# A change to a kernel

A Trainium2 kernel in raw Bass. Each change is traced through the code before it is run; then its result is given, and at the end why.

## The inputs

From the reference program:

~~~python
D_MODEL = 1024
BATCH = 1
SEQ = 256
DEPTH = 1
N_META = 16
GDN_HEADS = 8
GDN_DK = 128
GDN_DV = 128
CONV_WIDTH = 4
CHUNK = 64
ATT_HEADS = 8
ATT_KV_HEADS = 2
ATT_HD = 128
ATT_GROUP = ATT_HEADS // ATT_KV_HEADS
IDX_HEADS = 8
IDX_HD = 64
TOPK_MAX = 256
Q_BLOCK = 128
ROPE_THETA = 10000.0
D_FF = 4 * D_MODEL
EPS = 1e-6
GDN_QK_W = GDN_HEADS * GDN_DK
GDN_V_W = GDN_HEADS * GDN_DV
ATT_Q_W = ATT_HEADS * ATT_HD
ATT_KV_W = ATT_KV_HEADS * ATT_HD
SPLITS = (GDN_QK_W, GDN_QK_W, GDN_V_W, GDN_V_W, GDN_HEADS, GDN_HEADS,
          ATT_Q_W, ATT_KV_W, ATT_KV_W, IDX_HEADS * IDX_HD, IDX_HD, IDX_HEADS,
          D_MODEL, D_MODEL)
N_IN = sum(SPLITS)
DEPTH_2 = 2
HEAD_DIM = 64
MIX_HEADS = 12
MIX_WIDTH = MIX_HEADS * HEAD_DIM
MEM_HEADS = 4
MEM_WIDTH = MEM_HEADS * HEAD_DIM
MEM_LEN = 256
CONV_WIDTH_2 = 3
ROPE_DIM = HEAD_DIM // 4
ROPE_THETA_2 = 500000.0
MOBA_BLOCK = 256
MOBA_TOPK = 3
MOBA_Q_CHUNK = 16
D_FF_2 = 2816
N_EXPERTS = 8
TOP_K = 2
LN_EPS = 1e-5
def setup_inputs(seed=0):
    out = dict(first_inputs(seed))
    for name, value in second_inputs(seed + 1).items():
        if name != "x":
            out[name + "_2"] = value
    return out
def setup_inputs(seed=0):
    import zlib
    import numpy as np
    out = dict(_drawn_inputs(seed))
    spreads = {}
    factors = {'post_mlp_norm': 2.806}
    for name, (base, spread) in spreads.items():
        noise = np.random.default_rng([zlib.crc32(name.encode()), seed]).standard_normal(out[name].shape)
        drawn = base * np.exp(spread * noise) if base else spread * noise
        out[name] = jnp.asarray(drawn.astype(out[name].dtype))
    for name, factor in factors.items():
        out[name] = (out[name] * factor).astype(out[name].dtype)
    return out
~~~

## The kernel

This version passes the check below. Parts that the changes do not touch are left out, as marked.

~~~python
from contextlib import ExitStack
import numpy as np
import concourse.bass as bass
from concourse import mybir
F32 = mybir.dt.float32
F32R = mybir.dt.float32r
I32 = mybir.dt.int32
U32 = mybir.dt.uint32
ALU = mybir.AluOpType
ACT = mybir.ActivationFunctionType
AX = mybir.AxisListType.X
P = 128
NM = 16
SEQ = 256
# ... lines 15 to 84 left out
        self.now, self.passed, self.cast, self.last, self.tallied = None, {}, {}, None, None
    def stage(self, name):
        self.now = f"{self.name}_{name}"
    def did(self, *events):
        n = self.counts.total[self.now] = self.counts.total.get(self.now, 0) + 1
        self.last = (self.now, n)
        for ev in events:
            self.counts.value[ev] = (self.now, n)
        return self.sem(self.now), 1
# ... lines 94 to 100 left out
    def wait_ge(self, *events):
        for ev in events:
            name, n = self.counts.value.get(ev, (None, 0)) if isinstance(self.e, Idle) else self.counts.value[ev]
            if n > self.passed.get(name, 0):
                self.passed[name] = n
                self.e.wait_ge(self.sem(name), n)
# ... lines 107 to 113 left out
        self.turn, self.held, self.at, self.kept = 0, {}, {}, []
    def take(self, q, *key, keep=False):
        b = self.turn
        while b in self.kept:
            b = (b + 1) % len(self.banks)
        if keep:
            self.kept.append(b)
        self.turn = (b + 1) % len(self.banks)
        if b in self.held:
            q.wait_ge(*self.read.get(self.held[b], {}))
        self.held[b] = key
        self.at[key] = b
        return self.banks[b]
# ... lines 127 to 130 left out
    def drop(self, key, *events):
        for ev in events:
            self.read.setdefault(key, {})[ev] = True
class Pair:
    def __init__(self, hi, lo):
        self.hi, self.lo = hi, lo
class Weights:
    def __init__(self, tag):
        self.tag, self.blocks, self.at, self.slot, self.before = tag, [], {}, [], []
    def add(self, name, parts, shape):
        self.at[name] = len(self.blocks)
        self.blocks.append((parts, shape))
# ... lines 143 to 149 left out
def program(nc, A, cst, out):
    off, ncst = layout()
    ctx = ExitStack()
    with ctx:
# ... lines 154 to 171 left out
        bank = [ctx.enter_context(nc.psum_tensor(f"bank{i}", [P, 512], F32)) for i in range(8)]
        counts = Counts()
        plays, banks = emit(A, cst, out, sem, counts, off, arena, arena_r, ring, ring_r, hi_ring, C, vec, sm, posi, ix, flag, bank)
# ... lines 175 to 197 left out
def emit(A, cst, out, sem, counts, off, arena, arena_r, ring, ring_r, hi_ring, C, vec, sm, posi, ix, flag, bank):
# ... lines 199 to 224 left out
    B = Banks([b[:, :] for b in bank])
# ... lines 226 to 228 left out
    def source(w, k0, nk, c0, gw):
        return w[k0 * P:(k0 + nk) * P, c0:c0 + gw].rearrange("(k p) n -> p k n", p=P)
    def whole(v):
        return v
    W, WO = Weights("w"), Weights("o")
    win = A["w_in"][0]
# ... lines 235 to 245 stand in the diff
            up, down = A["w_gu_moe_2"][0, x], A["w_down_moe_2"][0, x]
            for j, (c0, n, nk) in enumerate(UPS):
                for side in range(2):
                    for k0 in range(0, 8, nk):
# ... lines 250 to 255 left out
    W.add(("ik", 0), [(lambda v: v[:, :, 0:64], source(win, 0, 8, C_IN["ik"], 64)),
                      (lambda v: v[:, :, 64:128], source(win, 0, 8, C_IN["ik"], 64))], (8, P))
    weigh("ak", win, C_IN["ak"], 256)
    weigh("av", win, C_IN["av"], 256)
    for name in ("aq", "gate_a", "gate_b"):
# ... lines 261 to 286 stand in the diff
    W.place(first_expert, NRAW, [NRAW, NRAW + 1] + [(first_expert + j) % NRAW for j in range(NRAW)])
    WO.place(0, NRAW, list(range(NBIG)))
    def halves(i, of):
        k, n = of.blocks[i][1]
        a, b = of.slot[i] * BLK, (i % NHI) * BLK
        return Pair(shaped(hi_ring[:, b:b + k * n], (k, n)), shaped(ring_r[:, a:a + k * n], (k, n)))
    def sp_blocks(q, of):
        for i, (parts, (k, n)) in enumerate(of.blocks):
            a = of.slot[i] * BLK
            slot = shaped(ring[:, a:a + k * n], (k, n))
            if of.before[i] is not None:
                q.wait_ge(("used", of.tag, of.before[i]))
# ... lines 299 to 303 left out
    def act_high(q, upto, of=None):
        of = of or W
        for i in range(q.cast.get(of.tag, 0), min(upto, len(of.blocks) - 1) + 1):
            m = int(np.prod(of.blocks[i][1]))
            a, b = of.slot[i] * BLK, (i % NHI) * BLK
            q.wait_ge(("in", of.tag, i))
            if i >= NHI:
                q.wait_ge(("used", of.tag, i - NHI))
            q.e.copy(hi_ring[:, b:b + m], ring[:, a:a + m]).then_inc(*q.did(("hi", of.tag, i)))
            q.cast[of.tag] = i + 1
    POOL_LOW = [W.at["aq", r] for r in range(1, 4)]
    def dve_low(q, upto, of=None):
        of = of or W
        for i in range(q.cast.get(of.tag, 0), min(upto, len(of.blocks) - 1) + 1):
            m = int(np.prod(of.blocks[i][1]))
            a, b = of.slot[i] * BLK, (i % NHI) * BLK
            q.cast[of.tag] = i + 1
            if of is W and i in POOL_LOW:
                continue
            q.wait_ge(("hi", of.tag, i))
            q.e.tensor_tensor(ring_r[:, a:a + m], ring[:, a:a + m], hi_ring[:, b:b + m].bitcast(F32), ALU.subtract).then_inc(*q.did(("lo", of.tag, i)))
# ... lines 325 to 328 left out
        q.e.tensor_tensor(ring_r[:, a:a + m], ring[:, a:a + m], hi_ring[:, b:b + m].bitcast(F32), ALU.subtract).then_inc(*q.did(("lo", W.tag, i)))
    def mm3(q, ps, a, b, first, last):
        q.e.matmul(ps, a[0], b[0], start=first, stop=False)
        q.e.matmul(ps, a[0], b[1], start=False, stop=False)
        return q.e.matmul(ps, a[1], b[0], start=False, stop=last)
    def pe_tiles(q, name, g, tile, x, x0, n, ready, j0=None):
# ... lines 335 to 337 left out
        for m in range(many):
# ... lines 339 to 341 left out
            for k in range(8):
                q.wait_ge(*ready(k))
                t = mm3(q, ps[:, 0:n], (w.hi[:, k, m * P:(m + 1) * P], w.lo[:, k, m * P:(m + 1) * P]),
                        (x.hi[:, k, x0:x0 + n], x.lo[:, k, x0:x0 + n]), k == 0, k == 7)
            t.then_inc(*q.did(("ps", tile, j), *([("used", W.tag, i)] if m == many - 1 else [])))
            yield j
    def pe_linear(q, name, g, tile, x, x0, n, ready, after=None):
# ... lines 349 to 351 left out
    def pe_opening(q, parts, x, x0, n, ready):
# ... lines 353 to 358 left out
                tiles.append((B.take(q, tile, 2 * g + m), w, m, [("ps", tile, 2 * g + m)] + ([("used", W.tag, i)] if m else [])))
        for k in range(8):
            q.wait_ge(*ready(k))
            for ps, w, m, ends in tiles:
                t = mm3(q, ps[:, 0:n], (w.hi[:, k, m * P:(m + 1) * P], w.lo[:, k, m * P:(m + 1) * P]),
# ... lines 364 to 389 stand in the diff
        q.wait_ge(("lo", W.tag, i))
        ps = B.take(q, tile, 2 * g + c)
        for k in range(8):
            q.wait_ge(*ready(k))
            t = mm3(q, ps[:, 0:256], (x.hi[:, k, c * P:(c + 1) * P], x.lo[:, k, c * P:(c + 1) * P]), (w.hi[:, k, :], w.lo[:, k, :]), k == 0, k == 7)
        t.then_inc(*q.did(("ps", tile, 2 * g + c), *([("used", W.tag, i)] if c else [])))
    def act_root_ahead(q):
        q.e.activation(idle1, one1, ACT.Sqrt).then_inc(*q.did())
# ... lines 398 to 414 left out
    for key, n in VECTORS:
# ... lines 416 to 425 left out
    blocks, first_blocks = at(19456, 16, 16), at(19712, 16, 16)
# ... lines 427 to 448 left out
    mg, xin2 = pair_at(13056, 8, SEQ), at(17152, 2, 1024)
    mix, n2, mix_gain = at(6528, 2, 1024), at(8576, 2, 1024), at(19200, 1024)
    mix_junk, x2_junk, qx2 = at(10624, 256), at(10880, 512), [at(11648 + SEQ * j, SEQ) for j in range(4)]
    mix_sq, x2_sq, r_mix, r_x2 = at(12672, 2, 4), at(12680, 2, 2), at(12684, 2), at(12686, 2)
    u_, dn = pair_at(2048, 32, SEQ), at(18432, 2, 1024)
    ut = [at(20480 + SEQ * j, SEQ) for j in range(4)]
    dn_gain, dn_junk, dn_sq, r_dn = at(22016, 1024), at(21504, 256), at(23040, 2, 4), at(23048, 2)
    xr, xv = at(0, 2, 1024), at(2048, 2, 1024)
# ... lines 457 to 463 left out
    mix2 = pair_at(6656, 8, SEQ)
# ... lines 465 to 472 left out
    gg = pair_at(6656, 22, SEQ)
# ... lines 474 to 488 left out
    alpha = float(4 ** 0.25)
# ... lines 490 to 509 left out
        ps = B.take(q, "small", 0, keep=True)
# ... lines 511 to 545 left out
        q.e.scalar_tensor_tensor(out=squares[1], in0=xin[:, 1, :], scalar=1.0, in1=xin[:, 1, :], op0=ALU.mult, op1=ALU.mult, accum_out=ss[:, 1:2]).then_inc(*q.did(("sums", 1)))
# ... lines 547 to 557 left out
        q.e.tensor_tensor(wsmall.lo, wsm, wsmall.hi.bitcast(F32), ALU.subtract).then_inc(*q.did(("lo", "small")))
# ... lines 559 to 580 left out
        ps = B.take(q, "rep")
# ... lines 582 to 584 left out
        ps = B.take(q, "cum")
# ... lines 586 to 618 left out
            q.e.tensor_tensor(aT[0:n, 8 * c:8 * c + 8], ps[0:n, 8:16], dtb[0:n, :], ALU.add).then_inc(*q.did(("at", c)))
# ... lines 620 to 673 left out
        ps = B.take(q, "decay", g[0])
# ... lines 675 to 678 left out
        ps, gl = B("decay", g[0]), slice(g[0], g[-1] + 1)
# ... lines 680 to 686 left out
        ps = B("decay", g[0])
# ... lines 688 to 702 left out
        ps = B.take(q, "beta", g[0])
# ... lines 704 to 712 left out
        dst, w0, c0 = chan[name]
# ... lines 714 to 720 left out
        dst, _, c0 = chan[name]
# ... lines 722 to 724 left out
        dst, w0, c0 = chan[name]
# ... lines 726 to 770 left out
        ps = B.take(q, "kT", g[0])
# ... lines 772 to 774 left out
        ps = B.take(q, "kk", g[0])
# ... lines 776 to 785 left out
            q.e.scalar_tensor_tensor(out=AT[:, m, :], in0=B("kk", g[0])[:, x * P:(x + 1) * P], scalar=rk[:, m:m + 1], in1=AT[:, m, :], op0=ALU.mult, op1=ALU.mult).then_inc(*q.did(("AT", g[0])))
# ... lines 787 to 793 left out
        ps = B.take(q, "vT", g[0])
# ... lines 795 to 804 left out
        ps = B.take(q, "qk", g[0])
# ... lines 806 to 960 left out
        q.e.tensor_tensor(blocks, blocks, first_blocks, ALU.add).then_inc(*q.did(("blocks",)))
# ... lines 962 to 990 left out
        ps = B.take(q, "D0", g[0])
# ... lines 992 to 1003 left out
        ps = B.take(q, "my", b)
# ... lines 1005 to 1011 left out
        ps = B.take(q, "mDT", b)
# ... lines 1013 to 1037 left out
        ps = B.take(q, "vn16")
# ... lines 1039 to 1092 left out
        ps = B.take(q, "y", i)
# ... lines 1094 to 1099 left out
        ps = B.take(q, "DT", i)
# ... lines 1101 to 1268 left out
        ps = B.take(q, "osum")
# ... lines 1270 to 1299 left out
        two = slice(2 * r, 2 * r + 2)
# ... lines 1301 to 1303 left out
        ps = B.take(q, "rope", *tile)
        q.wait_ge(*events)
        q.e.matmul(ps[:, 0:n], rot, d, start=True, stop=True).then_inc(*q.did(("ps", "rope", *tile)))
    def pool_rope(q, tile, d, cosn):
        q.wait_ge(("ps", "rope", *tile))
# ... lines 1309 to 1311 left out
        q.wait_ge(("ps", "rope", *tile), *free)
# ... lines 1313 to 1326 left out
        for c, (k0, n) in enumerate(((0, NM), (NM, P), (NM + P, P))):
# ... lines 1328 to 1357 left out
    def act_raw(q, name, j, dst, scale=1.0):
# ... lines 1359 to 1377 left out
        for c, (k0, n) in enumerate(((0, NM), (NM, P), (NM + P, P))):
# ... lines 1379 to 1392 left out
        nk = NM + P * (qt + 1)
# ... lines 1394 to 1570 left out
        for name, dst in GATED:
# ... lines 1572 to 1575 left out
        for name, dst in GATED:
# ... lines 1577 to 1586 left out
        for name, dst in GATED:
# ... lines 1588 to 1591 left out
    def act_sigmoids(q):
        for name, dst in GATED:
            q.wait_ge((name, 7))
            q.e.activation(dst, dst, ACT.Sigmoid).then_inc(*q.did(("sig", name)))
# ... lines 1596 to 1633 left out
    def sp_x_again(q):
        q.wait_all("dsa")
        q.e.dma_start(xin2, A["x"][0].rearrange("(a p) d -> p a d", p=P)).then_inc(*q.landed("in_x2", ("in", "x2")))
        sp_gain(q, "wo", "post_mix_norm", mix_gain)
    def act_keep(q, name, j, dst):
        q.wait_ge(("ps", name, j))
        q.e.copy(dst[:, j, :], B(name, j)[:, 0:SEQ]).then_inc(*q.did((name, j)))
        B.drop((name, j), (name, j))
    def dve_keep(q, name, j, dst):
        q.wait_ge(("ps", name, j))
        q.e.tensor_copy(dst[:, j, :], B(name, j)[:, 0:SEQ]).then_inc(*q.did((name, j)))
        B.drop((name, j), (name, j))
    def sp_memory(q):
        q.wait_ge(("ps", "wa", 7))
        q.e.dma_start(memin, A["mem_2"][0].rearrange("(a p) d -> p a d", p=P)).then_inc(*q.landed("in_mem", ("in", "mem")))
# ... lines 1649 to 1666 left out
    def dve_memory(q, layer):
        for c in range(2):
# ... lines 1669 to 1697 stand in the diff
            for hf in range(2):
# ... lines 1699 to 1709 left out
    def dve_weighed(q, ln, bufs, ks, gain, offset=None):
        for k in list(ks) + [ks[-1] + 1]:
# ... lines 1712 to 1721 left out
            if k - 1 in ks:
# ... lines 1723 to 1730 stand in the diff
        q.e.activation(root[:, c:c + 1], root[:, c:c + 1], ACT.Sqrt, bias=eps6, scale=1.0 / 1024).then_inc(*q.did(("rowroot", name, c)))
# ... lines 1732 to 1739 stand in the diff
        q.wait_ge(("rowroot", name, c))
        q.e.reciprocal(root[:, c:c + 1], root[:, c:c + 1]).then_inc(*q.did(("rowinv", name, c)))
        q.wait_ge(("rowinv", name, c))
    def dve_rows_normed(q, name, c, src, sums, root, more, event):
        dve_row_sum(q, name, c, sums, root)
        dve_row_inverse(q, name, c, root)
        q.wait_ge(("rowg", name, 3, c))
        for hf in range(2):
            part = slice(512 * hf, 512 * hf + 512)
            q.e.scalar_tensor_tensor(out=xr[:, c, part], in0=src[:, c, part], scalar=root[:, c:c + 1], in1=more[:, c, part], op0=ALU.mult, op1=ALU.add).then_inc(*q.did((*event, c, hf)))
    def sp_gain(q, name, key, dst):
# ... lines 1751 to 1760 stand in the diff
        pe_memory(q, 0, "v")
        pe_norm(q, "x2", n2)
        pe_memory(q, 1, "k")
# ... lines 1764 to 1782 stand in the diff
                q.e.activation(x2_junk, xr[:, c, 512 * hf:512 * hf + 512], ACT.Square, accum_out=x2_sq[:, c, hf:hf + 1]).then_inc(*q.did(("x2sq", c, hf)))
# ... lines 1784 to 1788 left out
        act_high(q, W.at[("mv", 1), 0])
        act_weighed(q, "x2", qx2, range(8))
# ... lines 1791 to 1809 stand in the diff
        for c in range(2):
            dve_row_inverse(q, "x2", c, r_x2)
            for hf in range(2):
                part = slice(512 * hf, 512 * hf + 512)
                q.e.tensor_scalar(n2[:, c, part], xr[:, c, part], r_x2[:, c:c + 1], None, ALU.mult).then_inc(*q.did(("z", "x2", c, hf)))
# ... lines 1815 to 1820 left out
    def pool_mix(q):
# ... lines 1822 to 1824 left out
        q.mark("mix")
# ... lines 1826 to 1832 stand in the diff
        for r in range(16):
            act_high(q, W.at["mlp_up", r] + 2)
            if r == 0:
                q.wait_all("mix")
            for j in (2 * r, 2 * r + 1):
# ... lines 1838 to 1841 left out
                B.drop(("mlp_up", j), ("relu", j))
# ... lines 1843 to 1861 stand in the diff
    def dve_mlp(q):
        for r in range(16):
            dve_low(q, W.at["mlp_up", r] + 2)
            for j in (2 * r, 2 * r + 1):
                q.wait_ge(("relu", j))
                q.e.tensor_tensor(ut[j % 4], ut[j % 4], ut[j % 4], ALU.mult).then_inc(*q.did(("usq", j)))
# ... lines 1868 to 1887 stand in the diff
        q.mark("mlp")
    def pool_mlp(q):
        q.mark("mlp")
    def dve_angles(q):
# ... lines 1892 to 1899 left out
        for big in (4096.0, 1.0):
            rest, parts = two_pi * big, []
            for bits in (8, 8):
                sc = 2.0 ** (bits - 1 - np.floor(np.log2(rest)))
                part = float(np.floor(rest * sc) / sc)
# ... lines 1905 to 1913 left out
            for part in parts:
                q.wait_ge(("ang", n[0]))
                q.e.scalar_tensor_tensor(out=ang, in0=kf, scalar=-part, in1=ang, op0=ALU.mult, op1=ALU.add).then_inc(*step())
# ... lines 1917 to 1923 left out
    def act_norm_roots(q, ln):
        act_root_ahead(q)
        for c in range(2):
            q.wait_ge(("mv", ln, c), ("eps",))
# ... lines 1928 to 1936 stand in the diff
        q.wait_ge(("moments", ln, 3, c))
# ... lines 1938 to 1940 left out
        q.wait_ge(("inv", ln, c))
# ... lines 1942 to 1951 stand in the diff
        q.e.tensor_tensor(xr[:, c, :], xv[:, c, :], gains[:, 0, :], ALU.mult).then_inc(*q.did(("y0", ln, c)))
        yield
        q.wait_ge(("y0", ln, c))
        q.e.tensor_tensor(xr[:, c, :], xr[:, c, :], gains[:, 1, :], ALU.add).then_inc(*q.did(("y", ln, c)))
# ... lines 1956 to 1959 left out
    def sp_gains(q, ln, names, li, *free):
        q.wait_ge(*free)
        for y, key in enumerate(names):
            r = vrows[key] + 8 * li
            q.e.dma_start(gains[:, y, :], A["vectors"][r:r + 8, :].rearrange("a (o b) -> o (a b)", o=1).to_broadcast([P, 1024])).then_inc(*q.landed("in_gains", ("in", "gains", ln)))
# ... lines 1965 to 2015 left out
    def act_pairs(q, H):
        nm, N = H.name, len(H.items)
        for i in range(N + 6):
            if i < N:
# ... lines 2020 to 2024 left out
                for e in range(2):
                    part = slice(e * nj * P, (e + 1) * nj * P)
                    q.e.activation(pb[:, part], ps[:, part], ACT.Exp, bias=H.top[i % 4][:, e:e + 1]).then_inc(*q.did(("exp", nm, i)))
# ... lines 2028 to 2040 left out
    def dve_pairs(q, H):
        nm, N = H.name, len(H.items)
        for i in range(N + 6):
            if i < N:
# ... lines 2045 to 2047 left out
                if u["causal"]:
                    last = ps[:, :, (nj - 1) * P:nj * P]
                    q.e.tensor_tensor(last, last, bc(cc("CB", P, 2 * P), 2), ALU.add).then_inc(*q.did(("masked", nm, i)))
# ... lines 2051 to 2066 left out
            if 0 <= i - 5 < N and (i - 5) % 2:
                u, qt = H.get(i - 5)[0:2]
                n, k, part = (i - 5) // 2, u["k2"], slice(qt * P, (qt + 1) * P)
# ... lines 2070 to 2075 left out
    def finish(pairs):
        for _ in pairs:
            pass
    def paired(nm, k):
        return [("mix2", nm, k - k % 2, qt) for qt in range(2)]
# ... lines 2081 to 2083 left out
    mem0 = Pairs("mem0", memory_pairs(0), 17452)
    def x3(k):
        return [("x", "x3", k - k % 2)]
    def pe_layer0(q):
        pe_opening(q, [("uc", r, "uc") for r in range(2)], X, 0, SEQ, x3)
        pe_linear(q, "uc", 2, "uc", X, 0, SEQ, x3)
        for r in range(3):
            pe_linear(q, "uh", r, "uh", X, 0, SEQ, x3)
        pe_linear(q, ("qm", 0), 0, ("qm", 0), X, 0, SEQ, x3)
# ... lines 2093 to 2099 stand in the diff
        act_raw(q, name, j, dst[:, j, :], 0.125)
    def act_layer0(q):
# ... lines 2102 to 2111 left out
        pairs = act_pairs(q, mem0)
        for r in range(3):
            act_high(q, W.at["ub", r] + 2)
# ... lines 2115 to 2122 stand in the diff
    def dve_layer0(q):
        for r in range(3):
            dve_low(q, W.at["uc", r] + 2)
# ... lines 2126 to 2141 left out
        for r in range(3):
            dve_low(q, W.at["ub", r] + 2)
            for j in (2 * r, 2 * r + 1):
                q.wait_ge(("ps", "ub", j), ("ztap", j, 2))
                q.e.tensor_tensor(uc[:, j, :], B("ub", j)[:, 0:SEQ], uc[:, j, :], ALU.mult).then_inc(*q.did(("ub", j)))
                B.drop(("ub", j), ("ub", j))
                if j:
# ... lines 2149 to 2157 stand in the diff
        q.wait_all("mlp")
        q.e.memset(zp[:, :, 0:2], 0.0).then_inc(*q.did(("zp0",)))
        q.mark("layer0")
    def pe_dense(q):
        pe_opening(q, [("dg", 0, "dg"), ("du", 0, "du")], X, 0, SEQ, lambda k: [("x", "a0", k)])
# ... lines 2163 to 2169 stand in the diff
        for j in range(11):
            act_high(q, W.at["dg", j] + 2)
            if j == 0:
                q.wait_all("layer0")
            for f in (2 * j, 2 * j + 1):
                q.wait_ge(("ps", "dg", f))
                if f >= 4:
                    q.wait_ge(("gg", f - 4))
                q.e.activation(gtmp[f % 4], B("dg", f)[:, 0:SEQ], ACT.Silu).then_inc(*q.did(("dsilu", f)))
                B.drop(("dg", f), ("dsilu", f))
# ... lines 2180 to 2188 stand in the diff
    def dve_dense(q):
        rest = dve_both_weighed(q, "a0")
        for j in range(11):
            dve_low(q, W.at["dg", j] + 2)
            dve_low(q, W.at["du", j] + 2)
            for f in (2 * j, 2 * j + 1):
# ... lines 2195 to 2197 left out
                if f:
                    dve_split(q, gg.hi[:, f - 1, :], gg.lo[:, f - 1, :], gtmp[(f - 1) % 4], ("gghi", f - 1), ("gg", f - 1))
# ... lines 2200 to 2209 stand in the diff
        q.mark("dense")
    ROPE_K = [(("kx", j), kx[:, j, :]) for j in range(6)]
    ROPE_Q = [(("qx", j), qx[:, j, :]) for j in range(6)]
    moba = Pairs("moba", memory_pairs(1) + [
# ... lines 2214 to 2217 left out
    def pe_layer1(q):
# ... lines 2219 to 2230 left out
        pe_linear(q, ("qm", 1), 0, ("qm", 1), X, 0, SEQ, xb0)
        q.mark("tokens")
# ... lines 2233 to 2239 stand in the diff
        for r in range(3):
            act_high(q, W.at["kx", r] + 2)
# ... lines 2242 to 2251 left out
                act_scaled(q, "qx", j, qx)
        act_high(q, W.at[("qm", 1), 0] + 2)
# ... lines 2254 to 2261 stand in the diff
            q.e.activation(yT[:, k, :], turned_part("a1", k), ACT.Identity, bias=vcol("ln1_b_2", 8 + k), scale=vcol("ln1_g_2", 8 + k)).then_inc(*q.did(("yT", "a1", k)))
            B.drop(("turned", "a1", k - k % 2), ("yT", "a1", k))
# ... lines 2264 to 2271 left out
    def dve_layer1(q):
# ... lines 2273 to 2293 left out
        dve_low(q, W.at[("qm", 1), 0] + 2)
        next(rest)
# ... lines 2296 to 2304 stand in the diff
    def pool_layer1(q):
# ... lines 2306 to 2315 left out
    def pe_router(q):
        q.wait_ge(("in", "router"))
        two = [B.take(q, "logits", c) for c in range(2)]
# ... lines 2319 to 2331 left out
        ps = B.take(q, "count")
        q.e.matmul(ps[:, 0:8], ones, sel[:, 0, :], start=True, stop=False)
        q.e.matmul(ps[:, 0:8], ones, sel[:, 1, :], start=False, stop=True).then_inc(*q.did(("ps", "count")))
    def act_router(q):
# ... lines 2336 to 2340 left out
        for c in range(2):
            q.e.activation(acc[:, c, :], xr[:, c, :], ACT.Copy, scale=alpha).then_inc(*q.did(("acc", "w", c, 0, -1), ("acc", "w", c, 1, -1)))
# ... lines 2343 to 2448 left out
        ps = R.banks.take(q, R.tag, "turn", x, f)
# ... lines 2450 to 2459 left out
    def pe_up(q, R, x):
        y0 = P * (x % 2)
        for j, (c0, n, nk) in enumerate(UPS):
            for side in range(2):
                ps = R.banks.take(q, R.tag, "up", x, j, side)
                for k0 in range(0, 8, nk):
# ... lines 2466 to 2471 left out
                    ends = [("ps", R.tag, "up", x, j, side), ("upped", R.tag, x)] if k == 7 else []
# ... lines 2473 to 2476 left out
        for j, (c0, n, nk) in enumerate(UPS):
# ... lines 2478 to 2487 left out
        for j, (c0, n, nk) in enumerate(UPS):
# ... lines 2489 to 2497 left out
        ps = [R.banks.take(q, R.tag, "down", x, hf) for hf in range(2)]
# ... lines 2499 to 2519 left out
        for hf in range(2):
# ... lines 2521 to 2527 left out
        for hf in range(2):
# ... lines 2529 to 2613 left out
        for y, key in enumerate(("ln2_g_2", "ln2_b_2")):
# ... lines 2615 to 2623 left out
    def dve_last(q):
# ... lines 2625 to 2631 left out
        for c in range(2):
# ... lines 2633 to 2635 left out
            for hf in range(2):
                part = slice(512 * hf, 512 * hf + 512)
                q.e.scalar_tensor_tensor(out=fin[:, c, part], in0=fin[:, c, part], scalar=lss[:, c:c + 1], in1=last_gb[:, 1, part], op0=ALU.mult, op1=ALU.add).then_inc(*q.did(("fin", c, hf)))
    def sp_last(q):
        for c in range(2):
            for hf in range(2):
                part = slice(512 * hf, 512 * hf + 512)
# ... lines 2643 to 2774 left out
    def sp(e):
        q = Engine(e, "sp", counts, sem)
        sp_first(q)
        for i in sp_blocks(q, W):
# ... lines 2779 to 2786 left out
            elif i == W.at["mlp_up", 2] + NRAW:
                q.wait_ge(("end", "mix", "pe"))
                sp_gain(q, "mlp_dn", "post_mlp_norm", dn_gain)
            elif i == W.at["uc", 0] + NRAW:
# ... lines 2791 to 2797 stand in the diff
        sp_beside(q)
# ... lines 2799 to 2827 left out
~~~

## The check

Each version is built for the chip and then run in the instruction-level simulator with its race detector on. The run must end, and the outputs must be finite and agree with the reference within bounds. A version can fail by a data race, a semaphore race, a deadlock, NaN or inf, wrong values, a read of memory that it has not written, or a refusal by the build. The simulator fills memory that was never written with NaN and refuses most reads of bytes that still belong to an earlier tile. The race detector takes semaphore waits and drains, with what follows from them, as order. Queue order serves between TensorE's matmuls and transposes, except in the row-tile case below; on another engine it does not order a compute instruction's write after an earlier compute instruction's read, whatever the distance. It also counts as data races, when nothing orders them, two engines on one PSUM bank and 32-partition quadrant, reads included; two matmuls from different row tiles of one tiling mode into one bank and quadrant; and two Pool instructions in which different Q7 cores both read or both write the same 16 partitions, the cores being counted from each operand's start partition. A wait on an engine's compute instruction covers its earlier compute instructions. Most reads of SBUF or PSUM bytes last written under another tensor's name are refused, padding included.

## Change 1, to the kernel above

~~~diff
--- before.py
+++ after.py
@@ -235,11 +235,11 @@
     def weigh(name, w, c0, ncols):
         for g in range(ncols // 256):
             W.add((name, g), [(whole, source(w, 0, 8, c0 + 256 * g, 256))], (8, 256))
-    def weigh_deep(name, w, KT):
-        for g in range(4):
-            for kb in range(0, KT, 8):
-                nk = min(8, KT - kb)
-                W.add((name, g, kb), [(whole, source(w, kb, nk, 256 * g, 256))], (nk, 256))
+    def weigh_rows(name, w, KT):
+        for hf in range(2):
+            for k0 in range(0, KT, 4):
+                nk = min(4, KT - k0)
+                W.add((name, hf, k0), [(whole, source(w, k0, nk, 512 * hf, 512))], (nk, 512))
     UPS = [(512 * j, 512, 4) for j in range(5)] + [(2560, 256, 8)]
     def weigh_experts(of):
         for x in range(8):
@@ -261,26 +261,26 @@
         weigh(name, win, C_IN[name], 1024)
     weigh("wa", A["w_branch_gdn"][0], 0, 1024)
     weigh("wb", A["w_branch_dsa"][0], 0, 1024)
-    weigh("wo", A["w_out"][0], 0, 1024)
+    weigh_rows("wo", A["w_out"][0], 8)
     for layer in range(2):
         weigh(("mk", layer), A["w_mem_kv_2"][layer], 0, 256)
         weigh(("mv", layer), A["w_mem_kv_2"][layer], 256, 256)
     weigh("mlp_up", A["w_up"][0], 0, 4096)
-    weigh_deep("mlp_dn", A["w_down"][0], 32)
+    weigh_rows("mlp_dn", A["w_down"][0], 32)
     weigh("uc", A["w_in_a_2"][0], 768, 768)
     weigh("uh", A["w_in_a_2"][0], 1536, 768)
     weigh(("qm", 0), A["w_in_a_2"][0], 2304, 256)
     weigh("ub", A["w_in_a_2"][0], 0, 768)
-    weigh(("o", 0), A["w_o_2"][0], 0, 1024)
+    weigh_rows(("o", 0), A["w_o_2"][0], 8)
     for j in range(11):
         W.add(("dg", j), [(whole, source(A["w_gu_dense_2"][0], 0, 8, 256 * j, 256))], (8, 256))
         W.add(("du", j), [(whole, source(A["w_gu_dense_2"][0], 0, 8, 2816 + 256 * j, 256))], (8, 256))
-    weigh_deep("dd", A["w_down_dense_2"][0], 22)
+    weigh_rows("dd", A["w_down_dense_2"][0], 22)
     weigh("kx", A["w_kv_shared_2"], 0, 768)
     weigh("vx", A["w_kv_shared_2"], 768, 768)
     weigh("qx", A["w_q_b_2"][0], 0, 768)
     weigh(("qm", 1), A["w_q_b_2"][0], 768, 256)
-    weigh(("o", 1), A["w_o_2"][1], 0, 1024)
+    weigh_rows(("o", 1), A["w_o_2"][1], 8)
     first_expert = len(W.blocks)
     weigh_experts(W)
     weigh_experts(WO)
@@ -364,26 +364,6 @@
                         (x.hi[:, k, x0:x0 + n], x.lo[:, k, x0:x0 + n]), k == 0, k == 7)
                 if k == 7:
                     t.then_inc(*q.did(*ends))
-    def pe_deep(q, name, KT, tile, x, ready, after):
-        for g in range(4):
-            ps = [B.take(q, tile, 2 * g + m) for m in range(2)]
-            for kb in range(0, KT, 8):
-                i = W.at[name, g, kb]
-                w = halves(i, W)
-                nk = W.blocks[i][1][0]
-                q.wait_ge(("lo", W.tag, i))
-                for m in range(2):
-                    for k in range(nk):
-                        kk = kb + k
-                        q.wait_ge(*ready(kk))
-                        t = mm3(q, ps[m][:, 0:SEQ], (w.hi[:, k, m * P:(m + 1) * P], w.lo[:, k, m * P:(m + 1) * P]),
-                                (x.hi[:, kk, :], x.lo[:, kk, :]), kk == 0, kk == KT - 1)
-                    ends = [("used", W.tag, i)] if m else []
-                    if kb + nk == KT:
-                        t.then_inc(*q.did(("ps", tile, 2 * g + m), *ends))
-                        after(2 * g + m)
-                    elif m:
-                        t.then_inc(*q.did(*ends))
     def pe_tokens(q, name, g, tile, x, ready, c):
         i = W.at[name, g]
         w = halves(i, W)
@@ -1669,29 +1649,38 @@
             q.wait_ge(("ps", ("mv", layer), c))
             q.e.tensor_copy(vms[layer][:, c, :, 0:64], B(("mv", layer), c)[:, 0:256].rearrange("p (h d) -> p h d", d=64)).then_inc(*q.did(("mv", layer, c)))
             B.drop((("mv", layer), c), ("mv", layer, c))
-    def pe_rows(q, name, tile, x, ready):
-        for r in range(4):
+    def row_blocks(name, KT):
+        return [(hf, k0, min(4, KT - k0)) for hf in range(2) for k0 in range(0, KT, 4)]
+    def pe_row_block(q, name, KT, tile, x, ready, hf, k0, c, two):
+        i = W.at[name, hf, k0]
+        w = halves(i, W)
+        nk = W.blocks[i][1][0]
+        q.wait_ge(("lo", W.tag, i))
+        for p in range(two):
+            part = slice(512 // two * p, 512 // two * (p + 1))
+            for k in range(k0, k0 + nk):
+                q.wait_ge(*ready(k))
+                t = mm3(q, B(tile, hf, c)[:, part], (x.hi[:, k, c * P:(c + 1) * P], x.lo[:, k, c * P:(c + 1) * P]),
+                        (w.hi[:, k - k0, part], w.lo[:, k - k0, part]), k == 0, k == KT - 1)
+            ends = [("used", W.tag, i)] if c and p == two - 1 else []
+            if k0 + nk == KT:
+                ends += [("ps", tile, 2 * hf + p, c)] if two == 2 else [("ps", tile, 2 * hf + r, c) for r in range(2)]
+            if ends:
+                t.then_inc(*q.did(*ends))
+    def pe_rows(q, name, KT, tile, x, ready):
+        for hf in range(2):
             for c in range(2):
-                pe_tokens(q, name, r, tile, x, ready, c)
-    def pe_deep_rows(q, name, KT, tile, x, ready):
-        for g in range(4):
-            ps = [B.take(q, tile, 2 * g + c) for c in range(2)]
-            for kb in range(0, KT, 8):
-                i = W.at[name, g, kb]
-                w = halves(i, W)
-                nk = W.blocks[i][1][0]
-                q.wait_ge(("lo", W.tag, i))
+                B.take(q, tile, hf, c)
+            starts = list(range(0, KT, 4))
+            for k0 in starts[:-2]:
                 for c in range(2):
-                    for k in range(nk):
-                        kk = kb + k
-                        q.wait_ge(*ready(kk))
-                        t = mm3(q, ps[c][:, 0:256], (x.hi[:, kk, c * P:(c + 1) * P], x.lo[:, kk, c * P:(c + 1) * P]),
-                                (w.hi[:, k, :], w.lo[:, k, :]), kk == 0, kk == KT - 1)
-                    ends = [("used", W.tag, i)] if c else []
-                    if kb + nk == KT:
-                        t.then_inc(*q.did(("ps", tile, 2 * g + c), *ends))
-                    elif c:
-                        t.then_inc(*q.did(*ends))
+                    pe_row_block(q, name, KT, tile, x, ready, hf, k0, c, 1)
+            for c in range(2):
+                for k0 in starts[-2:]:
+                    pe_row_block(q, name, KT, tile, x, ready, hf, k0, c, 2 if hf and c and k0 == starts[-1] else 1)
+            yield hf
+    def row_part(tile, r, c):
+        return B(tile, r // 2, c)[:, 256 * (r % 2):256 * (r % 2) + 256]
     def pe_norm(q, ln, src):
         two = [B.take(q, "turned", ln, k) for k in range(0, 8, 2)]
         for c in range(2):
@@ -1723,8 +1712,8 @@
                 q.wait_ge(("q", ln, k - 1))
                 dve_split(q, X.hi[:, k - 1, :], X.lo[:, k - 1, :], bufs[(k - 1) % 4], ("xhi", ln, k - 1), ("x", ln, k - 1))
     def act_row_squares(q, name, r, c, junk, sums):
-        q.wait_ge(("ps", name, 2 * r + c))
-        q.e.activation(junk, B(name, 2 * r + c)[:, 0:256], ACT.Square, accum_out=sums[:, c, r:r + 1]).then_inc(*q.did(("rowsq", name, r, c)))
+        q.wait_ge(("ps", name, r, c))
+        q.e.activation(junk, row_part(name, r, c), ACT.Square, accum_out=sums[:, c, r:r + 1]).then_inc(*q.did(("rowsq", name, r, c)))
         q.wait_ge(("rowsq", name, r, c))
     def act_row_root(q, name, c, root):
         q.wait_ge(("rowsum", name, c), ("eps",))
@@ -1732,8 +1721,8 @@
     def dve_row_gains(q, name, r, c, dst, gain):
         part = slice(256 * r, 256 * r + 256)
         q.wait_ge(("rowsq", name, r, c), ("in", "gain", name))
-        q.e.tensor_tensor(dst[:, c, part], B(name, 2 * r + c)[:, 0:256], gain[:, part], ALU.mult).then_inc(*q.did(("rowg", name, r, c)))
-        B.drop((name, 2 * r + c), ("rowg", name, r, c))
+        q.e.tensor_tensor(dst[:, c, part], row_part(name, r, c), gain[:, part], ALU.mult).then_inc(*q.did(("rowg", name, r, c)))
+        B.drop((name, r // 2, c), ("rowg", name, r, c))
     def dve_row_sum(q, name, c, sums, root):
         q.e.tensor_reduce(root[:, c:c + 1], sums[:, c, :], AX, ALU.add).then_inc(*q.did(("rowsum", name, c)))
     def dve_row_inverse(q, name, c, root):
@@ -1751,10 +1740,8 @@
         r = vrows[key]
         q.e.dma_start(dst, A["vectors"][r:r + 8, :].rearrange("a (o b) -> o (a b)", o=1).to_broadcast([P, 1024])).then_inc(*q.landed("in_gain", ("in", "gain", name)))
     def pe_mix(q):
-        for r in range(4):
-            for c in range(2):
-                pe_tokens(q, "wo", r, "wo", mg, lambda k: [("mg", k)], c)
-            if r == 1:
+        for hf in pe_rows(q, "wo", 8, "wo", mg, lambda k: [("mg", k)]):
+            if hf == 0:
                 q.wait_ge(("in", "mem"))
                 pe_turned(q, "memT", memin)
         pe_memory(q, 0, "k")
@@ -1764,19 +1751,21 @@
         pe_memory(q, 1, "v")
         q.mark("mix")
     def act_mix(q):
-        for r in range(4):
-            act_high(q, W.at["wo", r] + 2)
-            if r == 0:
+        for hf, k0, nk in row_blocks("wo", 8):
+            act_high(q, W.at["wo", hf, k0] + 2)
+            if (hf, k0) == (0, 0):
                 q.wait_all("merge")
-            if r == 2:
+            if (hf, k0) == (1, 0):
                 for k in range(0, 8, 2):
                     act_split(q, flat(memT.hi[:, k:k + 2, :]), B("memT", k), ("ps", "memT", k), ("memThi", k))
-            if r == 3:
-                act_root_ahead(q)
-            for c in range(2):
-                act_row_squares(q, "wo", r, c, mix_junk, mix_sq)
-                if r == 3:
-                    act_row_root(q, "wo", c, r_mix)
+            if k0 == 4:
+                if hf:
+                    act_root_ahead(q)
+                for c in range(2):
+                    for r in (2 * hf, 2 * hf + 1):
+                        act_row_squares(q, "wo", r, c, mix_junk, mix_sq)
+                    if hf:
+                        act_row_root(q, "wo", c, r_mix)
         for c in range(2):
             for hf in range(2):
                 q.wait_ge(("x2", c, hf))
@@ -1791,19 +1780,21 @@
         act_memory(q, 1)
         q.mark("mix")
     def dve_mix(q):
-        for r in range(4):
-            dve_low(q, W.at["wo", r] + 2)
-            if r == 0:
+        for hf, k0, nk in row_blocks("wo", 8):
+            dve_low(q, W.at["wo", hf, k0] + 2)
+            if (hf, k0) == (0, 0):
                 q.wait_all("merge")
-            if r == 2:
+            if (hf, k0) == (1, 0):
                 for k in range(0, 8, 2):
                     dve_split(q, flat(memT.hi[:, k:k + 2, :]), flat(memT.lo[:, k:k + 2, :]), B("memT", k), ("memThi", k), ("memT", k))
                     B.drop(("memT", k), ("memT", k))
-            for c in range(2):
-                dve_row_gains(q, "wo", r, c, mix, mix_gain)
-                if r == 3:
-                    q.wait_ge(("in", "x2"))
-                    dve_rows_normed(q, "wo", c, mix, mix_sq, r_mix, xin2, ("x2",))
+            if k0 == 4:
+                for c in range(2):
+                    for r in (2 * hf, 2 * hf + 1):
+                        dve_row_gains(q, "wo", r, c, mix, mix_gain)
+                    if hf:
+                        q.wait_ge(("in", "x2"))
+                        dve_rows_normed(q, "wo", c, mix, mix_sq, r_mix, xin2, ("x2",))
         for c in range(2):
             q.wait_ge(("x2sq", c, 1))
             dve_row_sum(q, "x2", c, x2_sq, r_x2)
@@ -1826,7 +1817,7 @@
     def pe_mlp(q):
         for r in range(16):
             pe_linear(q, "mlp_up", r, "mlp_up", X, 0, SEQ, lambda k: [("x", "x2", k)])
-        pe_deep_rows(q, "mlp_dn", 32, "mlp_dn", u_, lambda k: [("u", k)])
+        finish(pe_rows(q, "mlp_dn", 32, "mlp_dn", u_, lambda k: [("u", k)]))
         pe_norm(q, "x3", xr)
         q.mark("mlp")
     def act_mlp(q):
@@ -1843,19 +1834,20 @@
                 if j:
                     act_split(q, u_.hi[:, j - 1, :], ut[(j - 1) % 4], ("usq", j - 1), ("uhi", j - 1))
         act_split(q, u_.hi[:, 31, :], ut[31 % 4], ("usq", 31), ("uhi", 31))
-        for g in range(4):
-            for kb in range(0, 32, 8):
-                act_high(q, W.at["mlp_dn", g, kb] + 2)
-            if g == 1:
+        for hf, k0, nk in row_blocks("mlp_dn", 32):
+            act_high(q, W.at["mlp_dn", hf, k0] + 2)
+            if (hf, k0) == (1, 0):
                 q.wait_ge(("angle",))
                 q.e.activation(sin2, ang, ACT.Sin).then_inc(*q.did(("sin2",)))
                 q.e.activation(kf, ang, ACT.Sin, scale=0.5).then_inc(*q.did(("sinhalf",)))
-            if g == 3:
-                act_root_ahead(q)
-            for c in range(2):
-                act_row_squares(q, "mlp_dn", g, c, dn_junk, dn_sq)
-                if g == 3:
-                    act_row_root(q, "mlp_dn", c, r_dn)
+            if k0 == 28:
+                if hf:
+                    act_root_ahead(q)
+                for c in range(2):
+                    for r in (2 * hf, 2 * hf + 1):
+                        act_row_squares(q, "mlp_dn", r, c, dn_junk, dn_sq)
+                    if hf:
+                        act_row_root(q, "mlp_dn", c, r_dn)
         for k in range(0, 8, 2):
             act_split(q, X.hi[:, k:k + 2, :], B("turned", "x3", k).rearrange("p (a t) -> p a t", a=2), ("ps", "turned", "x3", k), ("xhi", "x3", k))
         q.mark("mlp")
@@ -1868,20 +1860,21 @@
                 if j:
                     dve_split(q, u_.hi[:, j - 1, :], u_.lo[:, j - 1, :], ut[(j - 1) % 4], ("uhi", j - 1), ("u", j - 1))
         dve_split(q, u_.hi[:, 31, :], u_.lo[:, 31, :], ut[31 % 4], ("uhi", 31), ("u", 31))
-        for g in range(4):
-            for kb in range(0, 32, 8):
-                dve_low(q, W.at["mlp_dn", g, kb] + 2)
-            if g == 0:
+        for hf, k0, nk in row_blocks("mlp_dn", 32):
+            dve_low(q, W.at["mlp_dn", hf, k0] + 2)
+            if (hf, k0) == (0, 12):
                 dve_angles(q)
-            if g == 2:
+            if (hf, k0) == (1, 12):
                 q.wait_ge(("sinhalf",))
                 q.e.tensor_tensor(kf, kf, kf, ALU.mult).then_inc(*q.did(("halfsq",)))
                 q.wait_ge(("halfsq",))
                 q.e.tensor_scalar(cos2, kf, -2.0, 1.0, ALU.mult, ALU.add).then_inc(*q.did(("cos2",)))
-            for c in range(2):
-                dve_row_gains(q, "mlp_dn", g, c, dn, dn_gain)
-                if g == 3:
-                    dve_rows_normed(q, "mlp_dn", c, dn, dn_sq, r_dn, xr, ("z", "x3"))
+            if k0 == 28:
+                for c in range(2):
+                    for r in (2 * hf, 2 * hf + 1):
+                        dve_row_gains(q, "mlp_dn", r, c, dn, dn_gain)
+                    if hf:
+                        dve_rows_normed(q, "mlp_dn", c, dn, dn_sq, r_dn, xr, ("z", "x3"))
         for k in range(0, 8, 2):
             dve_split(q, X.hi[:, k:k + 2, :], X.lo[:, k:k + 2, :], B("turned", "x3", k).rearrange("p (a t) -> p a t", a=2), ("xhi", "x3", k), ("x", "x3", k))
             B.drop(("turned", "x3", k), ("x", "x3", k))
@@ -1928,9 +1921,9 @@
             q.e.activation(rr[:, c:c + 1], mv[:, c, 1:2], ACT.Sqrt, bias=eps5).then_inc(*q.did(("root", ln, c)))
     def dve_rows_added(q, tile, r, c, ln, *free):
         part = slice(256 * r, 256 * r + 256)
-        q.wait_ge(("ps", tile, 2 * r + c), *free)
-        q.e.scalar_tensor_tensor(out=xv[:, c, part], in0=xr[:, c, part], scalar=alpha, in1=B(tile, 2 * r + c)[:, 0:256], op0=ALU.mult, op1=ALU.add).then_inc(*q.did(("v", ln, r, c)))
-        B.drop((tile, 2 * r + c), ("v", ln, r, c))
+        q.wait_ge(("ps", tile, r, c), *free)
+        q.e.scalar_tensor_tensor(out=xv[:, c, part], in0=xr[:, c, part], scalar=alpha, in1=row_part(tile, r, c), op0=ALU.mult, op1=ALU.add).then_inc(*q.did(("v", ln, r, c)))
+        B.drop((tile, r // 2, c), ("v", ln, r, c))
         q.wait_ge(("v", ln, r, c))
         q.e.bn_stats(parts6[:, c, 6 * r:6 * r + 6], xv[:, c, part]).then_inc(*q.did(("moments", ln, r, c)))
     def dve_rows_norm(q, ln, c):
@@ -1942,10 +1935,11 @@
         for hf in range(2):
             part = xv[:, c, 512 * hf:512 * hf + 512]
             q.e.tensor_scalar(part, part, mv[:, c, 0:1], rr[:, c:c + 1], ALU.subtract, ALU.mult).then_inc(*q.did(("z", ln, c, hf)))
-    def dve_rows_summed(q, tile, r, ln, free):
-        for c in range(2):
-            dve_rows_added(q, tile, r, c, ln, *free(c))
-            if r == 3:
+    def dve_rows_summed(q, tile, hf, ln, free):
+        for c in range(2):
+            for r in (2 * hf, 2 * hf + 1):
+                dve_rows_added(q, tile, r, c, ln, *free(c))
+            if hf:
                 dve_rows_norm(q, ln, c)
     def dve_rows_weighed(q, ln, c):
         q.wait_ge(("z", ln, c, 1), ("in", "gains", ln))
@@ -2093,7 +2087,7 @@
         pairs = pe_pairs(q, mem0)
         for r in range(3):
             pe_linear(q, "ub", r, "ub", X, 0, SEQ, x3, lambda j: advance(pairs, 2))
-        pe_rows(q, ("o", 0), "o0", mix2, lambda k: [("mix2", k)] if k < 6 else paired("mem0", k))
+        finish(pe_rows(q, ("o", 0), 8, "o0", mix2, lambda k: [("mix2", k)] if k < 6 else paired("mem0", k)))
         pe_norm(q, "a0", xv)
         q.mark("layer0")
     def act_scaled(q, name, j, dst):
@@ -2115,8 +2109,8 @@
             for j in (2 * r, 2 * r + 1):
                 act_split(q, mix2.hi[:, j, :], uc[:, j, :], ("ub", j), ("mix2hi", j))
                 advance(pairs, 2)
-        for r in range(4):
-            act_high(q, W.at[("o", 0), r] + 2)
+        for hf, k0, nk in row_blocks(("o", 0), 8):
+            act_high(q, W.at[("o", 0), hf, k0] + 2)
         act_norm_roots(q, "a0")
         act_weighed(q, "a0", qt, range(8))
         q.mark("layer0")
@@ -2149,9 +2143,10 @@
                     dve_split(q, mix2.hi[:, j - 1, :], mix2.lo[:, j - 1, :], uc[:, j - 1, :], ("mix2hi", j - 1), ("mix2", j - 1))
                 advance(pairs, 2)
         dve_split(q, mix2.hi[:, 5, :], mix2.lo[:, 5, :], uc[:, 5, :], ("mix2hi", 5), ("mix2", 5))
-        for r in range(4):
-            dve_low(q, W.at[("o", 0), r] + 2)
-            dve_rows_summed(q, "o0", r, "a0", lambda c: [("z", "x3", c, 1)])
+        for hf, k0, nk in row_blocks(("o", 0), 8):
+            dve_low(q, W.at[("o", 0), hf, k0] + 2)
+            if k0 == 4:
+                dve_rows_summed(q, "o0", hf, "a0", lambda c: [("z", "x3", c, 1)])
         dve_weighed(q, "a0", qt, range(8), vrows["ln1_g_2"], vrows["ln1_b_2"])
         q.mark("layer0")
     def pool_layer0(q):
@@ -2163,7 +2158,7 @@
         for j in range(1, 11):
             pe_linear(q, "dg", j, "dg", X, 0, SEQ, lambda k: [("x", "a0", k)])
             pe_linear(q, "du", j, "du", X, 0, SEQ, lambda k: [("x", "a0", k)])
-        pe_deep_rows(q, "dd", 22, "dd", gg, lambda k: [("gg", k)])
+        finish(pe_rows(q, "dd", 22, "dd", gg, lambda k: [("gg", k)]))
         pe_norm(q, "b0", xv)
         q.mark("dense")
     def act_dense(q):
@@ -2180,9 +2175,8 @@
             act_high(q, W.at["du", j] + 2)
             for f in (2 * j, 2 * j + 1):
                 act_split(q, gg.hi[:, f, :], gtmp[f % 4], ("gu", f), ("gghi", f))
-        for g in range(4):
-            for kb in range(0, 22, 8):
-                act_high(q, W.at["dd", g, kb] + 2)
+        for hf, k0, nk in row_blocks("dd", 22):
+            act_high(q, W.at["dd", hf, k0] + 2)
         act_norm_roots(q, "b0")
         act_weighed(q, "b0", qt, range(8))
         q.mark("dense")
@@ -2200,10 +2194,10 @@
             if j >= 2:
                 next(rest, None)
         dve_split(q, gg.hi[:, 21, :], gg.lo[:, 21, :], gtmp[21 % 4], ("gghi", 21), ("gg", 21))
-        for g in range(4):
-            for kb in range(0, 22, 8):
-                dve_low(q, W.at["dd", g, kb] + 2)
-            dve_rows_summed(q, "dd", g, "b0", lambda c: [("y", "a0", c)])
+        for hf, k0, nk in row_blocks("dd", 22):
+            dve_low(q, W.at["dd", hf, k0] + 2)
+            if k0 == 20:
+                dve_rows_summed(q, "dd", hf, "b0", lambda c: [("y", "a0", c)])
         dve_weighed(q, "b0", qt, range(8), vrows["ln2_g_2"], vrows["ln2_b_2"])
         q.mark("dense")
     def pool_dense(q):
@@ -2233,7 +2227,7 @@
         for tile, d in ROPE_Q[4:6]:
             pe_rope(q, tile, d, cc("R16"), ("raw", *tile))
         finish(pe_pairs(q, moba))
-        pe_rows(q, ("o", 1), "o1", mix2, lambda k: paired("moba", k))
+        finish(pe_rows(q, ("o", 1), 8, "o1", mix2, lambda k: paired("moba", k)))
         pe_norm(q, "a1", xv)
         q.mark("layer1")
     def act_layer1(q):
@@ -2254,8 +2248,8 @@
         for j in range(2):
             act_scaled(q, ("qm", 1), j, qm)
         finish(act_pairs(q, moba))
-        for r in range(4):
-            act_high(q, W.at[("o", 1), r] + 2)
+        for hf, k0, nk in row_blocks(("o", 1), 8):
+            act_high(q, W.at[("o", 1), hf, k0] + 2)
         act_norm_roots(q, "a1")
         for k in range(8):
             q.wait_ge(("ps", "turned", "a1", k - k % 2))
@@ -2296,9 +2290,10 @@
         next(rest, None)
         dve_rope_two(q, ROPE_Q, rope_q, 2)
         finish(dve_pairs(q, moba))
-        for r in range(4):
-            dve_low(q, W.at[("o", 1), r] + 2)
-            dve_rows_summed(q, "o1", r, "a1", lambda c: [("y", "b0", c)])
+        for hf, k0, nk in row_blocks(("o", 1), 8):
+            dve_low(q, W.at[("o", 1), hf, k0] + 2)
+            if k0 == 4:
+                dve_rows_summed(q, "o1", hf, "a1", lambda c: [("y", "b0", c)])
         for _ in dve_both_weighed(q, "a1"):
             pass
         q.mark("layer1")
@@ -2791,7 +2786,7 @@
                 sp_gains(q, "a0", ("ln1_g_2", "ln1_b_2"), 0, ("end", "mlp", "act"), ("end", "mlp", "dve"))
             elif i == W.at["dg", 6] + NRAW:
                 sp_gains(q, "b0", ("ln2_g_2", "ln2_b_2"), 0, ("y", "a0", 0), ("y", "a0", 1))
-            elif i == W.at[("o", 1), 3]:
+            elif i == W.at[("o", 1), 1, 4]:
                 sp_gains(q, "a1", ("ln1_g_2", "ln1_b_2"), 1, ("y", "b0", 0), ("y", "b0", 1))
             elif i == first_expert + NBIG:
                 look(q)
~~~

### Trace

1. The hunks, in the diff's order.
 - `weigh_deep` becomes `weigh_rows`: blocks of 4 k-tiles by 512 columns, keyed `(name, hf, k0)`.
 - The lists for `wo`, `mlp_dn`, `("o", 0)`, `dd` and `("o", 1)` use it.
 - `pe_deep` is removed.
 - `pe_rows` and `pe_deep_rows` become `row_blocks`, `pe_row_block`, a generator `pe_rows`, and `row_part`. PSUM keys become `(tile, hf, c)`, 512 columns wide; the `ps` events become `(tile, r, c)`.
 - `act_row_squares` and `dve_row_gains` read `row_part`, and `dve_row_gains` drops the shared key.
 - `act_mix` and `dve_mix` are relooped over `row_blocks`, `pe_mix` over `pe_rows`.
 - `pe_mlp`, `act_mlp`, `dve_mlp` likewise, with the angle work moved.
 - `dve_rows_added` and `dve_rows_summed` take the new keys.
 - layer0, dense and layer1 call the new forms on all three engines.
 - `sp`: the trigger index becomes `W.at[("o", 1), 1, 4]`.

2. Block sizes and counts. Old `wo`: 4 blocks of 8 × 256 = 2048 elements. New: hf 0, 1 by k0 0, 4, giving 4 blocks of 4 × 512 = 2048. `mlp_dn` goes from 4 × 4 = 16 to 2 × 8 = 16. `dd` goes from 4 × 3 = 12 to 2 × 6 = 12, with k0 = 20 holding nk = 2, that is 2 × 512 = 1024 elements. So every later block keeps its index, and no ring grows. `W.at[("o", 1), 1, 4]` is the fourth block, the one that `("o", 1), 3` named. These close.

3. Matmul operands. The stationary operand is `x.hi[:, k, c * P:(c + 1) * P]`, 128 columns; the moving one is `w.hi[:, k - k0, part]`, 512 or 256 columns. The output is 512 fp32 = 2 KiB, exactly one bank, which the Trainium skill's PSUM page allows. `k == 0` starts the group once over all 512 columns. When `two` is 2, part 0 and part 1 come at k = KT − 4 or later and both have `start=False`, so no bits are cleared in between. `wo` has starts `[0, 4]`, the last block being k0 = 4, so k = 0 is never in a split block; in `dd` the last is k0 = 20. On shapes and on cleared bits this closes.

4. Could the late two blocks deadlock the rings? For `wo`, hf 0: `starts[:-2]` is empty; PE runs c = 0 on blocks 0 and 4, then c = 1 on blocks 0 and 4. `("used", W.tag, i)` is posted at c = 1. ACT at `(0, 0)` runs `act_high(q, W.at["wo", hf, k0] + 2)`, so blocks 0, 1 and 2 are cast before any wait on `ps`; DVE splits as far. PE needs just blocks 0 and 1 for hf 0. At `(0, 4)` ACT casts block 3, which waits for `used` of 3 − NHI; were NHI as small as 3, that is block 0, which PE reaches with blocks 0 and 1 ready. For hf 1, blocks 2 and 3 are ready likewise. NHI's value is in a left-out line, but depths from 3 upward do not lock here.

5. Bank turnover. `B.take(q, tile, hf, c)` waits on the reads recorded for the earlier holder. `B.drop((name, r // 2, c), ("rowg", name, r, c))` is called for r = 0 and 1 into one dict key, so both events are kept. For `wo`, two banks per half are taken and `memT` follows. A retake does not overwrite unread data.

6. Who may touch one bank now? Formerly each `2 * r + c` had its own bank, with 256 columns used. Now `row_part` gives `B(tile, r // 2, c)[:, 256 * (r % 2):256 * (r % 2) + 256]`, so r = 0 and r = 1 of one c are in one bank, on all 128 partitions. Is the ACT reader of one r ordered against the DVE reader of the other?
 ACT at `(0, 4)`, c = 0: for r = 0, `q.wait_ge(("ps", name, r, c))`, then Square of columns 0–255, then `q.wait_ge(("rowsq", name, r, c))`. For r = 1, it waits for `("ps", "wo", 1, 0)`, which was posted by the same increment as r = 0's (two = 1), and squares columns 256–511 of the same bank.
 DVE at `(0, 4)`, c = 0, r = 0: `q.wait_ge(("rowsq", name, r, c), ("in", "gain", name))`, then a `tensor_tensor` reading columns 0–255 of that bank.
 Once rowsq(0, 0) counts, ACT goes on to r = 1 and DVE starts on r = 0. ACT's r = 1 square has no wait on `rowg` of r = 0, and DVE's r = 0 gain waits only for the first square. Neither is before the other.

7. Does any other line order them? Between the two squares, `act_mix` has just the loop; `act_row_root` comes after both, and only when `hf` is 1. On DVE, `dve_low` comes earlier. The gain load from `sp_gain` may hold DVE back, but a wait on that load orders nothing against ACT's second square. The wait on `rowsq` that formerly kept the two engines out of one bank now covers only half of it. The pair stays open: ACT read and DVE read, same bank, all four quadrants. The Trainium skill's PSUM page says that disjoint columns in one bank × quadrant still collide, ScalarE read with VectorE read included, and the check counts it too.

8. Is there a PE case as well? For hf = 1, c = 1, last block, `two` is 2. After p = 0, `("ps", tile, 2, 1)` is posted; PE goes on with 4 × 3 matmuls into columns 256–511 of that same bank. ACT (for `wo`, `mlp_dn`) or DVE in `dve_rows_added` (for `o0`, `dd`, `o1`) waits only for that event and reads columns 0–255. That is a TensorE write against a read in one bank, again with nothing between them.

9. Remaining places. The angle work at `(0, 12)` and `(1, 12)` keeps its order: `sinhalf` is made by ACT at `(1, 0)` and waited for at `(1, 12)`. `dve_rows_norm` runs after r = 2 and 3 for that c, with r = 0, 1 from hf 0, so all four `moments` exist. `dve_rows_normed` follows `rowg` 3. The `finish` calls exhaust the generators, so no half is skipped. The event names match on both sides.

10. Weighing. Shapes, indices, ring order and values hold. The bank sharing does not: the first meeting is `wo`, hf 0, c = 0, where ACT's square of r = 1 and DVE's gain of r = 0 read one bank unordered, on every schedule; the PE write against a reader follows in hf 1. The forecast is a data race by PSUM bank conflict.

Verdict before the run: it fails with a data race (chance of passing: 4 in 100).

### Result

The version failed with a data race.

~~~text
PsumBankConflict: PSUM bank conflict (core 0): DVE READ(bank1) and the earlier Activation READ(bank1) both use PSUM bank 1, partitions 0-31, and nothing orders them: the earlier instruction is Activation instruction #312 and engine DVE is only synchronized with Activation instructions through #311.
Prior Instruction I-20483 : ACT Activation wait:S[act_mix]>=21 out=[dt.float32@arena_set+10624:[[23400, 128], [1, 256]], dt.float32@arena_set+12673:[[23400, 128], [1, 1]]] in=[dt.float32@bank1_set+256:[[512, 128], [1, 256]], 0, 1, 0] func=ActivationFunctionType.Square  update:S[act_mix]++1
Current Instruction I-16756 : DVE TensorTensor wait:S[in_gain]>=16 out=[dt.float32@arena_set+6528:[[23400, 128], [1, 256]]] in=[dt.float32@bank1_set:[[512, 128], [1, 256]], dt.float32@arena_set+19200:[[23400, 128], [1, 256]]] op=AluOpType.mult  update:S[dve_mix]++1
~~~

## Trying a fix

Steps 6 and 7 found this: ACT #312 is the `wo` square for r = 1, c = 0 (bank1 from column 256, sum at 12673); DVE, synchronized only through #311, reads columns 0–255 for gain r = 0. Step 8's early half post is the same slip and needs mending too.

~~~diff
--- before.py
+++ after.py
@@ -1678,5 +1678,5 @@
             for c in range(2):
                 for k0 in starts[-2:]:
-                    pe_row_block(q, name, KT, tile, x, ready, hf, k0, c, 2 if hf and c and k0 == starts[-1] else 1)
+                    pe_row_block(q, name, KT, tile, x, ready, hf, k0, c, 1)
             yield hf
     def row_part(tile, r, c):
@@ -1721,5 +1721,5 @@
     def dve_row_gains(q, name, r, c, dst, gain):
         part = slice(256 * r, 256 * r + 256)
-        q.wait_ge(("rowsq", name, r, c), ("in", "gain", name))
+        q.wait_ge(("rowsq", name, r | 1, c), ("in", "gain", name))
         q.e.tensor_tensor(dst[:, c, part], row_part(name, r, c), gain[:, part], ALU.mult).then_inc(*q.did(("rowg", name, r, c)))
         B.drop((name, r // 2, c), ("rowg", name, r, c))
~~~

`r | 1` names the second square of each bank, so both gains follow both ACT reads. With `two` always 1, both `ps` events come from the bank's last matmul, so no reader meets a PE write. ACT's two squares wait on nothing from DVE in between, so no cycle arises. Tile takes and block counts stay as they were. What remains is a second fault hidden behind the first, in ring or arena turnover resting on left-out lines. Chance of passing: 85 in 100.

The patched version passed the check.

The run confirms the two edits together. Neither was run alone, and no run showed the early-post fault, which rests on the code. The patched version was not run on a chip. The patch cures the fault: `r | 1` adds only the missing order. It gives up the early post of the last bank's first half, so the `two == 2` branch is now dead code. No turnover fault appeared.

## Why change 1 failed

The rule comes from the message and from the Trainium skill's PSUM page: two engines may not use one bank and quadrant at once, two reads at disjoint columns included. Before the change each `2 * r + c` had its own bank, so one `rowsq` covered it. That page measured `PSUM_COLLISION` and mostly wrong data for overlapping readers, so a run on a chip can end with that error and wrong values when the two reads overlap (not run).

The trace in hindsight. The forecast was right. Steps 6 and 7 decided it, and the message names their very pair.

One slip: step 8 says "4 × 3 matmuls" while including `dd`, whose last block has nk = 2, so 2 × 3 = 6 follow there. Its second fault stands in the failing code, but the run stopped earlier, so it was not shown.

Step 4 rested on a left-out line for NHI; the patched version's pass shows that the actual depth does not lock.

To carry over. When a change merges two PSUM tiles into one bank, check every wait that ordered two engines on the old tiles, since it may now cover only part of the shared bank. Any two accesses by different engines to one bank and 32-partition quadrant need an order, in either direction, reads at disjoint columns included.
